# A change to a kernel

A Trainium2 kernel in raw Bass. Each change is traced through the code before it is run; then its result is given, and at the end why.

## The inputs

From the reference program:

~~~python
D_MODEL = 1024
BATCH = 1
SEQ = 512
DEPTH = 2
CHUNK = 64
RMS_EPS = 1e-6
DN_WIDTH = D_MODEL // 2
DN_DHEAD = 128
DN_HEADS = DN_WIDTH // DN_DHEAD
DN_CONV = 4
SA_WIDTH = D_MODEL // 4
SA_DHEAD = 64
SA_HEADS = SA_WIDTH // SA_DHEAD
SA_DKV = SA_DHEAD
IDX_HEADS = 4
IDX_DHEAD = 64
IDX_TOPK_MAX = 256
Q_BLOCK = 128
HG_WIDTH = D_MODEL // 4
HG_DHEAD = 64
HG_HEADS = HG_WIDTH // HG_DHEAD
D_MIX = DN_WIDTH + SA_WIDTH + HG_WIDTH
D_FF = 2816
FFN_CONV = 3
SPLIT_SIZES = (DN_WIDTH, DN_WIDTH, DN_WIDTH, DN_WIDTH, DN_HEADS, DN_HEADS,
               SA_WIDTH, SA_DKV, SA_DKV, IDX_HEADS * IDX_DHEAD, IDX_DHEAD, IDX_HEADS,
               HG_WIDTH, HG_WIDTH, HG_WIDTH, HG_WIDTH)
D_IN = sum(SPLIT_SIZES)
SPLIT_POINTS = tuple(int(p) for p in np.cumsum(SPLIT_SIZES)[:-1])
HEAD_DIM = 64
LRU_WIDTH = D_MODEL // 2
LRU_BLOCKS = LRU_WIDTH // HEAD_DIM
SB_HEADS = D_MODEL // 256
FOX_HEADS = D_MODEL // 256
SB_WIDTH = SB_HEADS * HEAD_DIM
CONV_WIDTH = 4
LRU_C = 8.0
def setup_inputs(seed=0):
    out = dict(first_inputs(seed))
    for name, value in second_inputs(seed + 1).items():
        if name != "x":
            out[name + "_2"] = value
    return out
def setup_inputs(seed=0):
    import zlib
    import numpy as np
    out = dict(_drawn_inputs(seed))
    spreads = {}
    factors = {'hg_lb': 7.337,
     'hg_norm': 2.996,
     'b_fgate_2': 34.216,
     'conv_b_2': 2.889,
     'b_rgate_2': 57.214,
     'b_igate_2': 32.888,
     'g_qk_2': 3.513}
    for name, (base, spread) in spreads.items():
        noise = np.random.default_rng([zlib.crc32(name.encode()), seed]).standard_normal(out[name].shape)
        drawn = base * np.exp(spread * noise) if base else spread * noise
        out[name] = __import__('jax').numpy.asarray(drawn.astype(out[name].dtype))
    for name, factor in factors.items():
        out[name] = (out[name] * factor).astype(out[name].dtype)
    return out
~~~

## The kernel

This version passes the check below. Parts that the changes do not touch are left out, as marked.

~~~python
import math
from contextlib import ExitStack
import concourse.bass as bass
import numpy as np
from concourse import mybir
F32 = mybir.dt.float32
F32R = mybir.dt.float32r
U32 = mybir.dt.uint32
ALU = mybir.AluOpType
AF = mybir.ActivationFunctionType
AX = mybir.AxisListType
P = 128
T = 512
D = 1024
KT = 8
NF = 22
HGROUPS = (6, 6, 5, 5)
# ... lines 18 to 48 left out
    at, out = 0, []
# ... lines 50 to 56 left out
    for g, (at, n) in enumerate(groups):
# ... lines 58 to 61 left out
def slab_plan(parts):
    out = []
    for kind, l, j in parts:
# ... lines 65 to 70 left out
        else:
            up, down, at = ("ffn_w_up", "ffn_w_down", (l,)) if kind == "ffn1" else ("w_ffn_up_2", "w_ffn_down_2", (l, j // 2))
# ... lines 73 to 80 left out
    where, at = {}, 0
# ... lines 82 to 92 left out
for _name, _n in [("ident", P), ("ones", P), ("bones", P), ("cumU", P), ("cumL", P), ("negL", P), ("negU", P),
                  ("mL", P), ("mU", 6 * P), ("negC", P), ("past", P), ("cmask", T), ("one", 1), ("eps", 1),
# ... lines 95 to 98 left out
def constants():
    c = np.zeros((P, NCONST), np.float32)
    def put(name, a):
        at, n = CONSTS[name]
# ... lines 103 to 105 left out
    same = r // 64 == s // 64
    put("ident", r == s)
# ... lines 108 to 114 left out
    put("mL", low[0])
    put("mU", np.concatenate([m.T for m in low], 1))
# ... lines 117 to 123 left out
def pack(inputs, parts):
    a = {k: np.asarray(v) for k, v in inputs.items()}
    plan = slab_plan(parts)
    w = np.zeros((max(len(plan), 1), P, KT, P), np.float32)
    for i, (name, at, k0, kn, runs) in enumerate(plan):
# ... lines 129 to 135 left out
    def put(name, l, v):
        prm[:v.shape[0], where[name, l]:where[name, l] + v.shape[1]] = v
    def cols(v):
        return v.reshape(-1, P).T
    for l in range(LAYERS):
# ... lines 141 to 150 left out
        for name in ("dn_a_log", "dn_dt_bias"):
            put(name, l, np.broadcast_to(a[name][l], (P, 4)))
    put("c_2", 0, cols(a["c_2"][0]))
    gates = np.zeros((LAYERS, P, 8, P), np.float32)
    for l in range(LAYERS):
        for g, name in enumerate(("w_rgate_2", "w_igate_2")):
            for j in range(8):
                s = slice(64 * (j % 2), 64 * (j % 2) + 64)
# ... lines 159 to 167 left out
HALF = (slice(0, T // 2), slice(T // 2, T))
# ... lines 169 to 179 left out
def ready(*tokens):
    return max([t[2] for t in flat(tokens)], default=0.0) + HOP
def width(ap):
    n = 1
    for s in ap.shape[1:]:
        n *= s
    return n
class Queue:
    def __init__(self, sem):
        self.sem, self.count, self.todo, self.met, self.free = sem, 0, [], {}, 0.0
    def add(self, emit, after, us):
        start, waits = self.free, []
        for sem, value, at in flat(after):
            start = max(start, at + HOP)
            if self.met.get(sem.name, 0) < value:
                self.met[sem.name] = value
                waits.append((sem, value))
        self.free = start + us
        self.count += 1
        self.todo.append((waits, emit, self.sem, 1))
        return (self.sem, self.count, self.free)
    def add_dma(self, emit, after, sem, value, us):
        start, waits = self.free, []
        for s, v, at in flat(after):
            start = max(start, at + HOP)
            if self.met.get(s.name, 0) < v:
                self.met[s.name] = v
                waits.append((s, v))
        self.free = start + us
        self.todo.append((waits, emit, sem, 16))
        return (sem, value, self.free + 2.0)
    def add_plain(self, emit, us):
        self.free += us
        self.todo.append(([], emit, None, 0))
# ... lines 214 to 220 left out
class Banks:
# ... lines 222 to 225 left out
    def take(self):
        while not self.idle:
            if self.lender and len(self.lender.idle) > 2:
                return self.lender.idle.pop(0)
            yield None
        return self.idle.pop(0)
    def give(self, bank, *tokens):
        self.home[bank.name].idle.append((bank, list(tokens)))
def program(nc, x, w, prm, cst, gates, ada, out, parts=PARTS):
    where, ncol = column_map()
    plan = slab_plan(parts)
    with ExitStack() as ctx:
        def sb(name, shape, dt=F32, scope=ctx):
            return scope.enter_context(nc.sbuf_tensor(name, shape, dt))
        def sem(name):
            return ctx.enter_context(nc.semaphore(name))
        SP, PE, ACT, DVE, POOL = (Queue(sem(f"s_{n}")) for n in ("sp", "pe", "act", "dve", "pool"))
# ... lines 243 to 247 left out
        hh = sb("hh", [P, KT, T], F32R)
# ... lines 249 to 261 left out
        main, side = Banks(ps[:3]), Banks(ps[3:])
        def C(name, i=0):
            at, n = CONSTS[name]
            return csts[:, at:at + n] if n <= P or name == "cmask" else csts[:, at + i * P:at + (i + 1) * P]
# ... lines 266 to 272 left out
                loaded[0] = sets[0]
        def act(o, i, func, *after, scale=1.0, bias=0.0, accum=None):
            table(func)
            us = 0.09 + width(o) / 1200 + 0.09 * (not isinstance(scale, float)) + 0.09 * (not isinstance(bias, float))
            if accum is None:
                return ACT.add(lambda e: e.activation(o, i, func, bias=bias, scale=scale), after, us)
            return ACT.add(lambda e: e.activation(o, i, func, bias=bias, scale=scale, accum_out=accum), after, us + 0.1)
        def tt(o, a, b, op, *after):
            return DVE.add(lambda e: e.tensor_tensor(o, a, b, op), after, 0.1 + width(o) / 960)
        def stt(o, a, s, b, op0, op1, *after):
            return DVE.add(lambda e: e.scalar_tensor_tensor(o, a, s, b, op0, op1), after, 0.13 + width(o) / 960)
        def ts(o, a, s1, s2, op0, op1, *after):
            if op1 is None:
                return DVE.add(lambda e: e.tensor_scalar(o, a, s1, None, op0), after, 0.13 + width(o) / 1900)
            return DVE.add(lambda e: e.tensor_scalar(o, a, s1, s2, op0, op1), after, 0.13 + width(o) / 1900)
        def vcopy(o, a, *after):
            return DVE.add(lambda e: e.tensor_copy(o, a), after, 0.1 + width(o) / 1200)
        def recip(o, a, *after):
# ... lines 291 to 299 stand in the diff
            us = 0.0
            for o, a, b, _, _ in items:
                n = width(b)
                us += 0.213 * max(n, 256) / 512 if b.dtype == F32R else max(n, a.shape[-1]) / 600
            def emit(e):
                for o, a, b, first, last in items:
                    r = e.matmul(o, a, b, start=first, stop=last)
                return r
            return PE.add(emit, after, us)
        def tr(items, *after):
            def emit(e):
                for o, a, i in items:
                    r = e.transpose(o, a, i)
                return r
            return PE.add(emit, after, 0.11 * len(items))
        def paced(f, n):
            def go(*a, **k):
                yield ready(*a[n:])
# ... lines 318 to 324 stand in the diff
        hfree = [[None, None] for _ in range(KT)]
        hbusy = {}
        have = {}
        live = []
        def need(*keys):
            for k in keys:
                while k not in have:
                    yield None
            return [have[k] for k in keys]
        class Weights:
            loads = splits = uses = 0
            ring = [(whi[i], wlo[i], [[], []]) for i in range(NSPLIT)]
            place = {}
            cut = set()
            held = {}
            landed = {}
            raw_free = {}
            room = []
# ... lines 343 to 359 left out
            def split(self):
# ... lines 361 to 369 left out
                cuts = [slice(0, n // 2), slice(n // 2, n)] if s in self.cut else [slice(0, n)]
                t1 = [act(hi[:, c], r[:, c], AF.Copy, t, free if len(cuts) == 1 else free[i]) for i, c in enumerate(cuts)]
                t2 = [tt(lo[:, c], r[:, c], hi[:, c].bitcast(F32), ALU.subtract, t, a) for c, a in zip(cuts, t1)]
                self.raw_free[s] = t2[-1]
                self.landed[s] = [[t1[0], t1[-1]], t2[-1]]
# ... lines 375 to 395 left out
            def free(self, s, t, early=None):
                hi, lo, _ = self.held.pop(s)
                if s not in self.place:
                    self.ring.append((hi, lo, [early or t, t]))
# ... lines 400 to 407 left out
        def product(bank, slab, rhs_hi, rhs_lo, toks, kts, c, *after):
            _, hi, lo, t_hi, t_lo = slab
            for k in range(kts):
                a = hi[:, k * P:(k + 1) * P]
                mm([(bank[:, c], a, rhs_hi(k)[:, c], k == 0, False), (bank[:, c], a, rhs_lo(k)[:, c], False, False)],
# ... lines 413 to 415 left out
            for k in range(0, kts, 2):
                ks = range(k, min(k + 2, kts))
                t = mm([(bank[:, c], lo[:, i * P:(i + 1) * P], rhs_hi(i)[:, c], False, i == kts - 1) for i in ks], t_lo)
                yield 0.0
            return t
        def project(rhs_hi, rhs_lo, toks, kts):
            bank, free = yield from main.take()
            slab = W.use()
            t = yield from product(bank, slab, rhs_hi, rhs_lo, toks, kts, slice(0, T), free)
# ... lines 425 to 435 left out
        def opening():
            out = []
            for n in range(BEGIN):
# ... lines 439 to 441 left out
                out.append((bank, W.use(), free))
            for h, c in enumerate(HALF):
                for k in range(KT):
                    while htok[k][h] is None:
                        yield None
                    b = slice(k * P, (k + 1) * P)
                    last = k == KT - 1
                    done = []
                    for bank, (_, hi, lo, t_hi, t_lo), free in out:
                        done.append(mm([(bank[:, c], hi[:, b], hh[:, k, c], k == 0, False), (bank[:, c], hi[:, b], hl[:, k, c], False, False),
# ... lines 452 to 461 left out
        def closing(tail, rhs_hi, rhs_lo, toks, kts, evac, then):
            table(AF.Ln)
            main.lender = side
            for n in range(KT - tail):
                bank, t = yield from project(rhs_hi, rhs_lo, toks, kts)
                main.give(bank, evac(n, bank, slice(0, T), None, t))
            slabs = []
            for h, c in enumerate(HALF):
                for n in range(tail):
                    bank, free = yield from main.take()
                    if h == 0:
                        slabs.append(W.use())
# ... lines 474 to 487 left out
                live.append([0.0, then(h)])
# ... lines 489 to 492 left out
        class Stats:
            def __init__(self):
                self.n, self.acc, self.last = [0, 0], [None, None], [None, None]
            def add(self, src, half, *after):
                hs = (0, 1) if half is None else (half,)
                c = slice(0, T) if half is None else HALF[half]
                i = self.n[hs[0]]
                free = [sq_free.get((h, "a" if i == 0 else i % 2)) for h in hs]
                dst = (sqa if i == 0 else sqb[i % 2])[:, c]
                t = act(dst, src, AF.Square, *after, free, scale=1.0 / 32)
                a = t
                if 0 < i < KT - 1:
                    a = ptt(sqa[:, c], dst, sqa[:, c], ALU.add, t, [self.acc[h] for h in hs])
                for h in hs:
                    self.n[h] += 1
                    if i < KT - 1:
                        self.acc[h] = a
                        if i:
                            sq_free[h, i % 2] = a
                    else:
                        self.last[h] = t
                return t
        def rstd(st, h):
# ... lines 516 to 518 left out
            t = mm([(bank[:, c], C("ones"), sqa[:, c], True, False), (bank[:, c], C("ones"), sqb[(KT - 1) % 2][:, c], False, True)],
# ... lines 520 to 523 left out
            return act(rs[:, c], rs[:, c], AF.Exp, t, scale=-0.5)
        def split_hi(i, src, *after, shift=None, half=None):
            c = slice(0, T) if half is None else HALF[half]
            free = hfree[i] if half is None else hfree[i][half]
            if shift is None:
                return act(hh[:, i, c], src, AF.Copy, *after, free)
            return act(hh[:, i, c], src, AF.Identity, *after, free, bias=shift)
        def split_lo(i, src, a, *after, shift=None, half=None):
            c = slice(0, T) if half is None else HALF[half]
# ... lines 533 to 670 left out
        def ffn(kind, l, j, then, beside):
            scope = ExitStack()
            ns = max(HGROUPS) * 2
# ... lines 674 to 704 left out
            def conv(i, tile, bank, t, dst, *after):
                x_ = dx[i]
# ... lines 707 to 816 left out
        def everyone():
            return [(q.sem, q.count, q.free) for q in (PE, ACT, DVE, POOL) if q.count]
        def blocks(ap, n=4):
            return ap.rearrange("p (b c) -> p b c", b=n)
        def spread(ap, n=4):
            return ap.unsqueeze(1).broadcast_to([ap.shape[0], n, ap.shape[1]])
        def B(i):
            return slice(i * P, (i + 1) * P)
        def H(i):
            return slice(64 * i, 64 * i + 64)
        def mixer1(l, then):
# ... lines 828 to 837 left out
            glt = sb(f"glt{l}", [P, 6, 8], F32, scope)
# ... lines 839 to 852 left out
            V, QV, KD, QKT = ([u(6 * h + i) for h in range(4)] for i in range(4))
            WQ = [u(6 * h + 4, 2).rearrange("p a b -> p (a b)") for h in range(4)]
            WORK = [(24, 25, 26, 27), (28, 29, 30, 31), (24, 25, 26, 27), (28, 29, 30, 31)]
# ... lines 856 to 861 left out
            VTOK = NEG[:, 1280:1536].rearrange("p (b d) -> p b d", b=4)
# ... lines 863 to 866 left out
            def conv_in(key, bank, t):
                yield from get(*([conv_free[0]] if conv_free[0] else []))
                b = scaled(XC, bank, slice(0, P), t, evict, *([hv[conv_free[0]]] if conv_free[0] else []))
                main.give(bank, b)
                conv_free[0] = "c" + key
                live.append([ready(b), conv(key, b)])
            def conv(key, b):
# ... lines 874 to 876 left out
                b = yield from xact(dst, XC, AF.Copy, b, arena, scale=w4(3))
                for k in (1, 2, 3):
                    b = yield from xstt(dst[:, k:], XC[:, 0:T - k], w4(3 - k), dst[:, k:], ALU.mult, ALU.add, b)
                hv["c" + key] = b
                if c == 2:
                    qkv = u(6 * h, 3)
                    yield ready(b)
                    hv["qkv", h] = act(qkv, qkv, AF.Silu, *(hv[f"c{x_}{h}"] for x_ in "qkv"))
            def plain(dst, free=arena, func=None, wait=()):
                def go(key, bank, t):
                    yield from get(*wait)
                    a = scaled(dst, bank, slice(0, P), t, free, *(hv[k] for k in wait))
# ... lines 889 to 891 left out
            def ki_in(key, bank, t):
                a = scaled(KI[0:64, :], bank, slice(0, 64), t, arena)
                b = scaled(KI[64:128, :], bank, slice(0, 64), t, arena)
                c = scaled(KB[64:76, :], bank, slice(64, 76), t, arena)
# ... lines 896 to 899 left out
            def kv_in(key, bank, t):
                yield from get("scored", "rows_read")
                a = scaled(KB[0:64, :], bank, slice(0, 64), t, arena)
                b = scaled(KI[64:128, :], bank, slice(64, 128), t, hv["scored"])
                c = scaled(KB[64:128, :], bank, slice(0, 64), t, hv["rows_read"])
                main.give(bank, c)
                hv["k"], hv["v"] = [a, c], b
            evac = {"ki": ki_in, "kv": kv_in}
# ... lines 908 to 918 left out
            def scalars():
# ... lines 920 to 922 left out
                t = tr([(bank[:, b * 12:b * 12 + 12], KB[64:76, B(b)], C("ident")[64:76, 64:76]) for b in range(4)], t, f)
                hv["rows_read"] = t
                t = vcopy(tk[:, :, :], bank[:, 0:48].rearrange("p (b c) -> p b c", b=4), t, arena)
                side.give(bank, t)
                hv["wi"] = ts(wi.rearrange("p (b c) -> p b c", b=4), tk[:, :, 0:4], 1.0 / 16, None, ALU.mult, None, t, arena)
                a = ts(yb[:, :, 0:4], tk[:, :, 4:8], -1.0, None, ALU.mult, None, t, arena)
                b = tt(yb[:, :, 4:8], tk[:, :, 8:12], spread(col("dn_dt_bias", l, 0, 4)), ALU.add, t, arena)
                t = yield from xact(sp[:, :, :], yb[:, :, :], AF.Abs, a, b, arena)
                t = yield from xact(sp[:, :, :], sp[:, :, :], AF.Exp, t, scale=-1.0)
                t = yield from xact(sp[:, :, :], sp[:, :, :], AF.Ln, t, bias=C("one"))
                t = yield from xstt(sp[:, :, :], yb[:, :, :], 0.0, sp[:, :, :], ALU.max, ALU.add, t)
                e = act(ea[:, :], col("dn_a_log", l, 0, 4), AF.Exp, t_in, arena)
                g = yield from xstt(gtok.rearrange("p (b c) -> p b c", b=4), sp[:, :, 4:8], -1.0, spread(ea[:, :]), ALU.mult, ALU.mult, t, e)
                yield ready(g)
                bank, f = yield from side.take()
                p = mm([(bank[:, 0:16], C("cumU"), gtok, True, True), (bank[:, 16:32], C("cumL"), gtok, True, True)], g, f)
                a = ts(gneg, bank[:, 0:16], -1.0, None, ALU.mult, None, p, arena)
                b = tt(gpb.rearrange("p (b c) -> p b c", b=4), bank[:, 0:16].rearrange("p (b c) -> p b c", b=4), sp[:, :, 0:4], ALU.subtract, p, t)
# ... lines 941 to 943 left out
                e = act(beta.rearrange("p (b c) -> p b c", b=4), sp[:, :, 0:4], AF.Exp, t, scale=-1.0)
                hv["tok"] = [g, a, b, c, d, e]
            def scores():
                yield from get("qi0", "qi1", "ki", "wi")
                t0 = DVE.add(lambda e: e.memset(NEG[:, 0:128], 0.0), [arena], 0.2)
                hv["neg", 0] = DVE.add(lambda e: e.memset(NEG[0:64, 64:128], -BIG), [t0], 0.2)
                rl, rfree = [sqa, sqb[0]], [arena, arena]
                tin = [hv["qi0"], hv["qi1"], hv["ki"], hv["wi"]]
                for blk in (3, 2, 1):
                    n = (blk + 1) * P
                    sc = NEG[:, NOFF[blk]:NOFF[blk] + n]
                    for hh in range(4):
                        yield ready(tin)
                        bank, f = yield from side.take()
                        p = mm([(bank[:, 0:n], QI[hh // 2][H(hh % 2), B(blk)], KI[H(hh % 2), 0:n], True, True)], tin, f)
# ... lines 959 to 964 left out
                        else:
                            t = yield from xstt(sc, rl[r][:, 0:n], s, sc, ALU.mult, ALU.add, a, t)
                        rfree[r] = t
                    t = DVE.add(lambda e, s=sc, n=n: e.memset(s[0:64, n - 64:n], BARRED), [t], 0.1)
                    hv["score", blk] = t
                hv["scored"] = [p, rfree]
            def choose(blk):
# ... lines 972 to 975 left out
                for i in range(TOPK // 8):
                    yield ready(t)
                    t = DVE.add(lambda e: e.max(m, sc), [t, arena], us)
                    yield ready(t)
                    t = DVE.add(lambda e: e.match_replace(sc, m, sc, PICKED), [t], us)
                hv["neg", blk] = yield from xts(sc, sc, PICKED, -BIG, ALU.not_equal, ALU.mult, t)
            def dn_head(h):
                v, q, k, Tm = V[h], QV[h], KD[h], QV[h]
                tmp, e1, e2, Um = (u(i) for i in WORK[h])
# ... lines 985 to 991 left out
                for x_, bias in ((k, 0.0), (q, C("lnq"))):
                    t = yield from xact(tmp, x_, AF.Square, tin, t_tmp)
                    yield ready(t)
                    bank, f = yield from side.take()
                    t = mm([(bank[:, :], C("ones"), tmp, True, True)], t, f)
                    t = yield from xact(tmp, bank[:, :], AF.Ln, t, bias=C("eps"))
                    side.give(bank, t)
                    t = yield from xact(tmp, tmp, AF.Exp, t, scale=-0.5, bias=bias)
                    t_tmp = tq = yield from xtt(x_, x_, tmp, ALU.mult, t)
                    if x_ is k:
                        tk_ = t_tmp
                yield ready(tok)
                bank, f = yield from side.take()
                p = mm([(bank[:, B(b)], gtok[:, b * 4 + h:b * 4 + h + 1].broadcast_to([P, P]), C("cumU"), True, True)
                        for b in range(4)], tok, f)
                a = yield from xtt(blocks(e1), spread(C("negL")), blocks(bank[:, :]), ALU.subtract, p, wf)
                b = yield from xtt(blocks(e2), spread(C("negU")), blocks(bank[:, :]), ALU.add, p, wf)
                c = yield from xact(tmp, bank[:, :], AF.Exp, p, a, b, t_tmp)
                side.give(bank, a, b, c)
                for i in range(4):
                    t1 = yield from xact(e1[:, B(i)], e1[:, B(i)], AF.Exp, a, bias=gpb[:, i * 4 + h:i * 4 + h + 1])
# ... lines 1013 to 1019 stand in the diff
                    t2 = yield from xact(e2[:, B(i)], e2[:, B(i)], AF.Exp, b, bias=gneg[:, i * 4 + h:i * 4 + h + 1])
                yield ready(tq, tk_)
                bank, f = yield from side.take()
                p = mm([(bank[:, B(b_)], k[:, B(b_)], q[:, B(b_)], True, True) for b_ in range(4)], tk_, tq, f)
                t_qk = yield from xtt(QKT[h], bank[:, :], e2, ALU.mult, p, t2, arena)
                side.give(bank, t_qk)
                pair = lambda x_, r: x_.rearrange("p (n r c) -> p n r c", r=2, c=64)[:, :, r, :]
# ... lines 1027 to 1035 stand in the diff
                t_U = yield from xact(Um, bank[:, :], AF.Copy, p, wf)
                side.give(bank, t_U)
                hv["dn1", h] = [tk_, d, g, t_qk, tok]
                live.append([0.0, dn_rest(h, tmp, e2)])
# ... lines 1040 to 1054 stand in the diff
                        bank, f = yield from side.take()
                        p = tr([(bank[:, B(b)], Um[:, B(b)], C("ident")) for b in range(4)], t_U, f)
                        t_T = yield from xact(Tm, bank[:, :], AF.Copy, p, y_free)
                        side.give(bank, t_T)
                yield from get(("rest", h))
                t_kd, t_bk, t_bv = hv["rest", h]
                yield ready(t_U, t_bk)
                bank, f = yield from side.take()
                p = mm([(bank[:, B(b)], e2[:, B(b)], Um[:, B(b)], True, True) for b in range(4)], t_U, t_bk, f)
                for r in range(2):
                    t_w = yield from xact(wq[:, :, r, r, :], pair(bank[:, :], r), AF.Copy, p, scale=-1.0)
                side.give(bank, t_w)
                yield ready(t_U, t_bv)
                bank, f = yield from side.take()
                p = mm([(bank[:, B(b)], Um[:, B(b)], bv[:, B(b)], True, True) for b in range(4)], t_U, t_bv, f)
                t_u = yield from xact(V[h], bank[:, :], AF.Copy, p, y_free)
                side.give(bank, t_u)
                hv["work", h] = [p, t_m]
                hv["dn", h] = [d, g, t_qk, t_kd, t_w, t_u]
            def dn_rest(h, tmp, e2):
# ... lines 1075 to 1078 left out
                p = tr([(bank[:, B(b_)], v[:, B(b_)], C("ident")) for b_ in range(4)], tin, f)
                hv["v_read", h] = p
                for i in range(4):
                    t_bv = yield from xact(bv[:, B(i)], bank[:, B(i)], AF.Copy, p, d, g, scale=beta[:, i * 4 + h:i * 4 + h + 1])
# ... lines 1083 to 1085 left out
                p = tr([(bank[:, B(b_)], k[:, B(b_)], C("ident")) for b_ in range(4)], tk_, f)
                for i in range(4):
                    t_kd = yield from xts(KD[h][:, B(i)], bank[:, B(i)], begl[:, i * 4 + h:i * 4 + h + 1], None, ALU.mult, None, p, tok)
                for i in range(4):
                    t_bk = yield from xact(e2[:, B(i)], bank[:, B(i)], AF.Copy, p, t_kd, t_qk, scale=beg[:, i * 4 + h:i * 4 + h + 1])
                side.give(bank, t_kd, t_bk)
                hv["rest", h] = [t_kd, t_bk, t_bv]
            def dn_scan(i):
# ... lines 1094 to 1096 left out
                two = lambda x_: x_.rearrange("p (h v) -> p h v", h=2)
# ... lines 1098 to 1103 left out
                for n in range(8):
                    p_, mine, other, cols = n // 2, H(n % 2), H(1 - n % 2), H(n)
                    if n:
                        yield ready(t_S)
                        bo, f = yield from side.take()
                        p = mm([(bo[:, B(j)], WQ[h][:, B(n)], S[:, j, :], True, True) for j, h in enumerate(hs)], t_S, tin, f)
                        t_u = yield from xtt(uu[mine], two(bo[mine, 0:256]), vv[mine, :, B(p_)], ALU.add, p, u_free[n % 2])
                        a = act(O[other, p_], two(bo[other, 0:256]), AF.Copy, p, t_u, tin)
# ... lines 1112 to 1118 left out
                    if n < 7:
                        p2 = mm([(bk[:, B(j)], KD[h][mine, B(p_)], ur(j), True, True) for j, h in enumerate(hs)], t_u, tin, f)
                    u_free[n % 2] = p = mm([(bk[other, B(2 + j)], QKT[h][mine, cols], ur(j), True, True) for j, h in enumerate(hs)], t_u, tin, f)
                    if n < 7:
                        for j, h in enumerate(hs):
                            if n:
                                t_S = yield from xstt(S[:, j, :], S[:, j, :], glt[:, h, n:n + 1], bk[:, B(j)], ALU.mult, ALU.add, p2, p, t_S)
                            else:
                                t_S = yield from xcopy(S[:, j, :], bk[:, B(j)], p2, p, tin)
                    if n:
                        a = yield from xtt(O[other, p_], two(bk[other, 256:512]), O[other, p_], ALU.add, p, a)
                    else:
                        a = yield from xcopy(O[other, p_], two(bk[other, 256:512]), p, tin)
                    side.give(bk, a, t_S)
                hv["scan", i] = [a, O]
            def dn_out(h):
                (ta, O), = yield from get(("scan", h // 2))
# ... lines 1136 to 1138 left out
                p = tr([(bank[:, B(b)], O[:, b, h % 2, :], C("ident")) for b in range(4)], ta, f)
                sw = lambda x_, r: x_.rearrange("p (n r c) -> p n r c", r=2, c=64)[:, :, r, :]
                for r in range(2):
                    t_o = yield from xact(sw(o, r), sw(bank[:, :], 1 - r), AF.Copy, p)
# ... lines 1143 to 1146 left out
                t = mm([(bank[:, :], C("ones"), tmp, True, True)], t, f)
                t = yield from xact(tmp, bank[:, :], AF.Ln, t, bias=C("eps"), scale=1.0 / P)
                side.give(bank, t)
                t = yield from xact(tmp, tmp, AF.Exp, t, scale=-0.5)
                t = yield from xstt(o, o, col("dn_norm", l), tmp, ALU.mult, ALU.mult, t, t_o)
                yield from get("gates", f"z{h}")
                t = yield from xtt(o, o, z, ALU.mult, t, hv["gates"])
# ... lines 1154 to 1156 left out
            def gates():
                keys = ["z0", "z1", "z2", "z3", "cg0", "cg1"]
                yield from get(*keys)
                for g in (GATE[4], GATE[5], u(38, 2), u(40, 2)):
                    t = yield from xact(g, g, AF.Silu, *(hv[k] for k in keys))
                hv["gates"] = t
            def bounds():
                h0, h1 = col("hg_lb", 0, 0, 2), col("hg_lb", 1, 0, 2)
                lb, rest, lnrest, d = (lbs[:, i, :] for i in range(4))
                t = tt(d, h1, h0, ALU.subtract, t_in, arena)
                a = act(lb, d, AF.Abs, t)
                a = act(lb, lb, AF.Exp, a, scale=-1.0)
                a = act(lb, lb, AF.Ln, a, bias=C("one"))
                b = stt(lnrest, d, 0.0, lb, ALU.max, ALU.add, a)
                b = ts(lnrest, lnrest, -1.0, None, ALU.mult, None, b)
                c = stt(lb, d, 0.0, lb, ALU.min, ALU.subtract, b)
                c = act(lb, lb, AF.Exp, c)
                d = act(rest, lnrest, AF.Exp, b)
                hv["lb"] = [b, c, d]
            def hgrn(j):
                W2 = evict if j else arena
                yield from get("lb", f"cf{j}", f"cq{j}", f"ci{j}")
# ... lines 1179 to 1185 stand in the diff
                if l == 0:
                    t = yield from xstt(KL, f_, 0.0, QL, ALU.min, ALU.subtract, t2, W2)
                    b0 = 0.0
                else:
                    lb, rest, lnrest = (lbs[:, i, j:j + 1] for i in range(3))
                    a = yield from xts(VT, f_, 0.0, None, ALU.min, None, hv[f"cf{j}"], W2)
                    a = yield from xact(VT, VT, AF.Exp, a)
                    b = yield from xts(E, E, lb, lb, ALU.mult, ALU.add, t2, hv["lb"])
                    b = yield from xstt(E, VT, rest, E, ALU.mult, ALU.add, a, b)
                    a = yield from xts(VT, E, 2.0 ** -40, None, ALU.is_lt, None, b)
                    c = yield from xts(KL, VT, 2.0 ** 62 - 1.0, 1.0, ALU.mult, ALU.add, a, W2)
                    b = yield from xtt(E, E, KL, ALU.mult, b, c)
                    b = yield from xact(E, E, AF.Ln, b)
                    b = yield from xstt(E, VT, -62.0 * math.log(2.0), E, ALU.mult, ALU.add, a, b)
                    t = yield from xtt(KL, E, QL, ALU.subtract, b, c, t2)
                    b0 = lnrest
                tB = yield from xscan(Bc, C("cmask"), KL, ALU.mult, ALU.add, t, W2)
                a = yield from xstt(f_, f_, 0.0, QL, ALU.max, ALU.add, t, t2)
                tk_ = yield from xact(f_, f_, AF.Exp, a, hv["lb"], scale=-1.0, bias=b0)
# ... lines 1205 to 1211 stand in the diff
                a = a0 = yield from xtt(QL, k, QL, ALU.mult, a, tk_)
                yield ready(a)
                bank, f = yield from side.take()
                p = tr([(bank[:, B(b)], QL[:, B(b)], C("ident")) for b in range(4)], a, f)
                tkd = yield from xact(KDT, bank[:, :], AF.Copy, p, W2)
                side.give(bank, tkd)
                ql_free = p
                bank, f = yield from side.take()
                p = tr([(bank[:, B(b)], iv[:, B(b)], C("ident")) for b in range(4)], hv[f"ci{j}"], f)
# ... lines 1221 to 1246 stand in the diff
                    bank, f = yield from side.take()
# ... lines 1248 to 1256 stand in the diff
                    nb = T // (2 * m)
                    bv_ = Bc.rearrange("p (n c) -> p n c", n=nb)
                    ref = bv_[:, :, m - 1:m].broadcast_to([P, nb, m])
                    eq = E[:, 0:256].rearrange("p (n c) -> p n c", n=nb)
                    ek = E[:, 256:512].rearrange("p (n c) -> p n c", n=nb)
# ... lines 1262 to 1278 stand in the diff
                yield ready(tA, tqd)
                bank, f = yield from side.take()
# ... lines 1281 to 1289 stand in the diff
                hv["hg", j] = [p, t, tA, tS]
                if j:
                    fetch(l, hv["hg", 1])
            def hgrn_out(j):
                yield from get(("hg", j), f"cg{j}")
                o, tmp = HGQ[j], HGF[j]
                t = yield from xact(tmp, o, AF.Square, hv["hg", j])
                yield ready(t)
                bank, f = yield from side.take()
                t = mm([(bank[:, :], C("bones"), tmp, True, True)], t, f)
                t = yield from xact(tmp, bank[:, :], AF.Ln, t, bias=C("eps"), scale=1.0 / 64)
                side.give(bank, t)
                t = yield from xact(tmp, tmp, AF.Exp, t, scale=-0.5)
                t = yield from xstt(o, o, col("hg_norm", l), tmp, ALU.mult, ALU.mult, t)
                yield from get("gates")
                t = yield from xtt(o, o, GATE[4 + j], ALU.mult, t, hv["gates"])
                yield from get("w_in")
                yield from split_h(6 + j, o, t)
                hv["o", 6 + j] = True
            def values():
                t, = yield from get("v")
                bank, f = yield from side.take()
                p = tr([(bank[:, H(b)], KI[64:128, B(b)], C("ident")[64:128, 64:128]) for b in range(4)], t, f)
                tv = yield from xact(VTOK, bank[:, 0:256].rearrange("p (b d) -> p b d", b=4), AF.Copy, p, arena)
                side.give(bank, tv)
                hv["vtok"] = [tv, p]
            def dsa(jj):
# ... lines 1317 to 1319 left out
                tv = hv["vtok"]
                prf, ptf = hv["scored"], tv
                smf = [arena, arena]
                for blk in range(4):
# ... lines 1324 to 1327 left out
                    for hh in range(2):
                        yield ready(hv["neg", blk], prf)
                        bank, f = yield from side.take()
                        p = mm([(bank[:, 0:n], BQ[jj][H(hh), B(blk)], KB[H(hh), 0:n], True, True)], hv[f"bq{jj}"], hv["k"], f)
                        mx, nb, sm_, ri = (sm[:, 2 * jj + hh, i:i + 1] for i in range(4))
                        pr = PR[hh][:, 0:n]
                        yield ready(p)
                        t = DVE.add(lambda e, o=pr, a=bank[:, 0:n], b=neg, c=mx: e.tensor_tensor_reduce(
                            o, a, b, 1.0, -3.0e38, ALU.add, ALU.max, c), [p, prf, smf[hh], hv["neg", blk]], 0.1 + n / 960)
                        side.give(bank, t)
                        t = yield from xts(nb, mx, -0.125, None, ALU.mult, None, t)
                        t = yield from xact(pr, pr, AF.Exp, t, scale=0.125, bias=nb, accum=sm_)
# ... lines 1340 to 1343 left out
                    for s in range(blk + 1):
                        yield ready(tp_)
                        bank, f = yield from side.take()
                        p = tr([(bank[:, B(hh)], PR[hh][:, B(s)], C("ident")) for hh in range(2)], tp_, f)
                        t = yield from xact(PT, bank[:, 0:256], AF.Copy, p, ptf)
# ... lines 1349 to 1351 left out
                        ptf = p = mm([(bo[H(hh), 0:P], VTOK[:, s, :], PT[:, B(hh)], s == 0, s == blk) for hh in range(2)], t, tv, fo)
                    b = yield from xact(BQ[jj][:, B(blk)], bo[:, 0:P], AF.Copy, p)
# ... lines 1354 to 1357 left out
            for g in (scalars(), scores(), *[dn_scan(i) for i in range(2)],
                      *[dn_head(h) for h in range(4)], choose(3), choose(2), choose(1), hgrn(0), hgrn(1), values(), dsa(0), dsa(1),
                      gates(), *[hgrn_out(j) for j in range(2)], *[dn_out(h) for h in range(4)]):
                live.append([0.0, g])
# ... lines 1362 to 1371 left out
            def evac_y(n, bank, c, half, t):
                d = tt(y[n][:, c], bank[:, c], y[n][:, c], ALU.add, t, ytok[n])
# ... lines 1374 to 1379 left out
            for n in range(KT):
                bank, t = yield from h_project(OUT1[0], 4)
                d = act(y[n], bank[:, :], AF.Copy, t, done)
# ... lines 1383 to 1389 left out
        def mixer2(l, then):
# ... lines 1391 to 1408 left out
            Q = {"s": [u(0), u(1)], "f": [u(2), u(3)]}
            K = {"s": [u(4), u(5)], "f": [u(6), u(7)]}
            VT = {c: u(i, 2).rearrange("p a (b v) -> p (a b) v", b=2) for c, i in (("s", 8), ("f", 10))}
# ... lines 1412 to 1417 left out
            FD = [[u(48), rs[:, :]], [tp[2][:, :], sqa[:, :]]]
# ... lines 1419 to 1421 left out
            def attn_in(key, bank, t):
                c, w_, j = key[0], key[1], int(key[2])
                if w_ == "v":
                    a = act(VR[j], bank[:, :], AF.Copy, t, vr_free[j])
                else:
                    dst = (Q if w_ == "q" else K)[c][j]
                    a = act(dst, bank[:, :], AF.Copy, t, arena, scale=0.125 if key[:2] == "sq" else 1.0)
                main.give(bank, a)
                hv[key] = a
                if w_ == "v":
                    live.append([ready(a), values(c, j)])
                return
                yield
            def values(c, j):
                bank, f = yield from side.take()
                p = tr([(bank[:, B(b)], VR[j][:, B(b)], C("ident")) for b in range(4)], hv[f"{c}v{j}"], f)
                vr_free[j] = p
                a = yield from xact(VT[c][:, :, B(j)], blocks(bank[:, :]), AF.Copy, p, arena)
# ... lines 1440 to 1447 left out
            def lx_in(key, bank, t):
                j = int(key[2])
                w4 = lambda k: col("conv_w_2", l, j * 4 + k)
                b = act(X[j], bank[:, :], AF.Identity, t, arena, scale=w4(3), bias=col("conv_b_2", l, j))
                for k in (1, 2, 3):
                    b = stt(X[j][:, k:], bank[:, 0:T - k], w4(3 - k), X[j][:, k:], ALU.mult, ALU.add, b)
# ... lines 1454 to 1457 left out
            def lg_in(key, bank, t):
                a = act(Y[int(key[2])], bank[:, :], AF.Copy, t, arena)
# ... lines 1460 to 1470 left out
            def decay():
# ... lines 1472 to 1474 left out
                t = act(la, la, AF.Exp, t, scale=-1.0)
                t = act(la, la, AF.Ln, t, bias=C("one"))
                a = ts(c8, v, -1.0, 0.0, ALU.mult, ALU.max, t_in, arena)
                a = tt(n8, c8, la, ALU.add, a, t, arena)
                b = ts(c8, n8, -8.0, None, ALU.mult, None, a)
                c = ts(n8, n8, 8.0, None, ALU.mult, None, a, b)
                hv["decay"] = [b, c]
            def lru_gates(j):
                tx, = yield from get(f"lx{j}")
                t = []
                for i, (dst, b) in enumerate(((R[j], "b_rgate_2"), (I[j], "b_igate_2"))):
                    yield ready(tx, gt)
                    bank, f = yield from side.take()
                    p = mm([(bank[:, :], GW[:, 4 * i + j, :], X[j], True, True)], tx, gt, f)
                    t.append((yield from xts(dst, bank[:, :], col(b, l, j), None, ALU.add, None, p, arena)))
                    side.give(bank, t[i])
                hv["gate", j] = [p, t]
            def lru():
                t, *_ = yield from get(*[("gate", j) for j in range(4)], "decay")
                t = [hv["gate", j] for j in range(4)]
                t1 = yield from xact(u(27, 4), u(27, 4), AF.Sigmoid, t)
                t2 = act(u(31, 4), u(31, 4), AF.Sigmoid, t)
                yield ready(t1)
                ta = [act(A_[j], R[j], AF.Exp, t1, hv["decay"], arena, scale=lam[:, 1, j:j + 1]) for j in range(4)]
                th = [act(R[j], R[j], AF.Tanh, ta[j], scale=lam[:, 2, j:j + 1]) for j in range(4)]
                ti, tv = [], []
# ... lines 1501 to 1534 left out
            def weigh(c, jj, blk, PR, toks, ptf):
                tv = hv[f"{c}t{jj}"]
# ... lines 1537 to 1608 left out
            def fox_norm(w_, j):
                x_, = yield from get(f"f{w_}{j}")
                tmp, x_ = FD[j][w_ == "k"], (Q if w_ == "q" else K)["f"][j]
# ... lines 1612 to 1620 left out
            def fox(jj):
# ... lines 1622 to 1626 left out
                for blk in range(4):
# ... lines 1628 to 1631 left out
                    mx, nb, s_, ri = ([sm[:, 2 * jj + hh, i:i + 1] for hh in two] for i in range(4))
# ... lines 1633 to 1770 left out
def kernel(**inputs):
# ... lines 1772 to 1776 left out
    for name in _NAMES:
        a = np.ascontiguousarray(packed[name])
        arrays[f"in_{name}"] = a
        args.append(nc.dram_tensor(f"in_{name}", a.shape, mybir.dt.from_np(a.dtype), kind="ExternalInput").ap())
    args.append(nc.dram_tensor("out_x", (P, KT, T), F32, kind="ExternalOutput").ap())
# ... lines 1782 to 1785 left out
~~~

## The check

Each version is built for the chip and then run in the instruction-level simulator with its race detector on. The run must end, and the outputs must be finite and agree with the reference within bounds. A version can fail by a data race, a semaphore race, a deadlock, NaN or inf, wrong values, a read of memory that it has not written, or a refusal by the build. The simulator fills memory that was never written with NaN and refuses most reads of bytes that still belong to an earlier tile. The race detector takes semaphore waits and drains, with what follows from them, as order. Queue order serves between TensorE's matmuls and transposes, except in the row-tile case below; on another engine it does not order a compute instruction's write after an earlier compute instruction's read, whatever the distance. It also counts as data races, when nothing orders them, two engines on one PSUM bank and 32-partition quadrant, reads included; two matmuls from different row tiles of one tiling mode into one bank and quadrant; and two Pool instructions in which different Q7 cores both read or both write the same 16 partitions, the cores being counted from each operand's start partition. A wait on an engine's compute instruction covers its earlier compute instructions. Most reads of SBUF or PSUM bytes last written under another tensor's name are refused, padding included.

## Change 1, to the kernel above

~~~diff
--- before.py
+++ after.py
@@ -291,9 +291,13 @@
             return DVE.add(lambda e: e.reciprocal(o, a), after, 0.07 + width(o) / 160)
         def scan(o, d0, d1, op0, op1, *after):
             return DVE.add(lambda e: e.tensor_tensor_scan(o, d0, d1, 0.0, op0, op1), after, 0.13 + width(o) / 960)
-        def pick(o, mask, a, *after):
-            m = mask.unsqueeze(1).broadcast_to([P, o.shape[1], mask.shape[1]]).bitcast(U32)
-            return DVE.add(lambda e: e.copy_predicated(o, m, a), after, 0.13 + width(o) / 960)
+        def pick(o, mask, a, m, up, *after):
+            def part(x_, n):
+                return x_.rearrange("p (b n c) -> p b n c", b=n, c=2 * m)[:, :, :, m * up:m * up + m]
+            o = part(o, 4)
+            a = part(a, 4) if a.shape[-1] == T else a.rearrange("p (b n c) -> p b n c", b=4, c=m)
+            k = part(mask, 1).broadcast_to(o.shape).bitcast(U32)
+            return DVE.add(lambda e: e.copy_predicated(o, k, a), after, 0.13 + width(o) / 960)
         def ptt(o, a, b, op, *after):
             return POOL.add(lambda e: e.tensor_tensor(o, a, b, op), after, 0.15 + width(o) / 470)
         def mm(items, *after):
@@ -318,7 +322,7 @@
                 return f(*a, **k)
             return go
         xact, xtt, xstt, xts, xcopy, xrecip, xscan, xpick = (paced(f, n) for f, n in (
-            (act, 3), (tt, 4), (stt, 6), (ts, 6), (vcopy, 2), (recip, 2), (scan, 5), (pick, 3)))
+            (act, 3), (tt, 4), (stt, 6), (ts, 6), (vcopy, 2), (recip, 2), (scan, 5), (pick, 5)))
         t_prm = SP.add_dma(lambda e: e.dma_start(prms[:, :], prm), [], s_in[0], 16, 1.2)
         xtok = []
         htok = [[None, None] for _ in range(KT)]
@@ -1013,7 +1017,7 @@
                 yield ready(tk_)
                 bank, f = yield from side.take()
                 p = mm([(bank[:, B(b)], k[:, B(b)], k[:, B(b)], True, True) for b in range(4)], tk_, f)
-                t_m = yield from xtt(e1, bank[:, :], e1, ALU.mult, p, t1)
+                t_m = yield from xstt(e1, bank[:, :], -1.0, e1, ALU.mult, ALU.mult, p, t1)
                 side.give(bank, t_m)
                 g = yield from xcopy(glt[:, h, :], tmp[:, 63::64], c, arena)
                 for i in range(4):
@@ -1027,9 +1031,9 @@
                 wq = WQ[h].rearrange("p (n r s c) -> p n r s c", r=2, s=2, c=64)
                 for r in range(2):
                     d = yield from xtt(wq[:, :, r, 1 - r, :], pair(q, r), pair(tmp, r), ALU.mult, tq, c, arena)
-                M, Ym = e1, v
-                t = yield from xstt(blocks(Tm), blocks(M), -1.0, spread(C("mL")), ALU.mult, ALU.mult, t_m, d, p)
-                t_T = yield from xtt(blocks(Tm), blocks(Tm), spread(C("ident")), ALU.add, t)
+                M, Ym = e1, v[:, 0:256]
+                t = yield from xact(blocks(Tm), spread(C("ident")), AF.Copy, d, p)
+                t_T = yield from xpick(Tm, C("mL"), M, 1, 0, t_m, t)
                 yield ready(t_T)
                 bank, f = yield from side.take()
                 p = tr([(bank[:, B(b)], Tm[:, B(b)], C("ident")) for b in range(4)], t_T, f)
@@ -1040,15 +1044,17 @@
                 yield from get(("v_read", h))
                 y_free = hv["v_read", h]
                 for i in range(1, 6):
+                    m = 1 << i
+                    up = lambda b: Um[:, B(b)].rearrange("p (n c) -> p n c", c=2 * m)[:, :, m:2 * m]
                     yield ready(t_U)
                     bank, f = yield from side.take()
-                    p = mm([(bank[:, B(b)], M[:, B(b)], Um[:, B(b)], True, True) for b in range(4)], t_U, t_m, f)
-                    t = yield from xact(Ym, bank[:, :], AF.Copy, p, y_free, scale=-1.0)
+                    p = mm([(bank[:, H(b)], M[:, B(b)], up(b), True, True) for b in range(4)], t_U, t_m, f)
+                    t = yield from xact(Ym, bank[:, 0:256], AF.Copy, p, y_free)
                     side.give(bank, t)
                     yield ready(t)
                     bank, f = yield from side.take()
-                    y_free = p = mm([(bank[:, B(b)], Tm[:, B(b)], Ym[:, B(b)], True, True) for b in range(4)], t, t_T, f)
-                    t_U = yield from xpick(blocks(Um), C("mU", i), blocks(bank[:, :]), p, t_U)
+                    y_free = p = mm([(bank[:, H(b)], Tm[:, B(b)], Ym[:, H(b)], True, True) for b in range(4)], t, t_T, f)
+                    t_U = yield from xpick(Um, C("mU", i), bank[:, 0:256], m, 1, p, t_U)
                     side.give(bank, t_U)
                     if i < 5:
                         yield ready(t_U)
@@ -1179,7 +1185,7 @@
                 f_, q, iv = HGF[j], HGQ[j], HGI[j]
                 E, QL, KL, Bc, VT, KDT, S1 = HW[j]
                 A0, A1 = KDT, iv
-                SS = S1.rearrange("p (n v) -> p n v", n=8)
+                SS = S1[:, 0:448].rearrange("p (v n) -> p v n", n=7)
                 t = yield from xact(E, f_, AF.Abs, hv[f"cf{j}"], W2)
                 t = yield from xact(E, E, AF.Exp, t, scale=-1.0)
                 t2 = yield from xact(QL, E, AF.Ln, t, W2, bias=C("one"))
@@ -1205,7 +1211,8 @@
                 k = f_
                 tq = hv[f"cq{j}"]
                 e = yield from xact(E, Bc, AF.Exp, tB, t)
-                tgl = yield from xcopy(glt[:, 4 + j, :], E[:, 63::64], e, arena)
+                tgl = yield from xcopy(glt[:, 4 + j, 1:], E[:, 127::64], e, arena)
+                tgl = [tgl, DVE.add(lambda e_: e_.memset(glt[:, 4 + j, 0:1], 0.0), [arena], 0.1)]
                 bl = blocks(Bc, 8)
                 a = yield from xtt(blocks(QL, 8), bl[:, :, 63:64].broadcast_to([P, 8, 64]), bl, ALU.subtract, tB, a)
                 a = yield from xact(QL, QL, AF.Exp, a)
@@ -1221,26 +1228,14 @@
                 tv = yield from xact(VT, bank[:, :], AF.Copy, p, t, W2)
                 iv_free = p
                 side.give(bank, tv)
-                z = DVE.add(lambda e: e.memset(SS[:, 0, :], 0.0), [W2], 0.1)
+                gl = yield from xact(QL[:, 0:448].rearrange("p (v n) -> p v n", n=7), glt[:, 4 + j, 0:7].unsqueeze(1).broadcast_to([P, 64, 7]),
+                                     AF.Copy, tgl, ql_free)
                 yield ready(tv, tkd)
-                kv = []
-                for r in range(2):
-                    bank, f = yield from side.take()
-                    ns = range(r, 7, 2)
-                    p = mm([(bank[:, B(n // 2)], KDT[H(r), B(n // 2)], VT[H(r), B(n // 2)], True, True) for n in ns], tkd, tv, f)
-                    kv.append((bank, p))
-                kv_read = [kv[0][1], kv[1][1]]
-                tS = [z, tgl]
-                for n in range(7):
-                    bank, p = kv[n % 2]
-                    t = []
-                    for r in (H(0), H(1)):
-                        c = slice(n // 2 * P + r.start, n // 2 * P + r.stop)
-                        t.append(stt(SS[r, n + 1, :], SS[r, n, :], glt[r, 4 + j, n:n + 1], bank[r, c], ALU.mult, ALU.add, p, tS, W2))
-                    tS = t
-                    yield ready(t)
-                side.give(kv[0][0], tS)
-                side.give(kv[1][0], tS)
+                bank, f = yield from side.take()
+                kv_read = p = mm([(bank[H(hh), 0:448].rearrange("p (v n) -> p v n", n=7)[:, :, n], KDT[H(n % 2), B(n // 2)][:, H(hh)],
+                                   VT[H(n % 2), B(n // 2)][:, H(hh)], True, True) for n in range(7) for hh in range(2)], tkd, tv, f)
+                tS = yield from xscan(S1[:, 0:448], QL[:, 0:448], bank[:, 0:448], ALU.mult, ALU.add, p, gl, W2)
+                side.give(bank, tS)
                 AT = [A0, A1]
                 tA = [None, None]
                 for hh in range(2):
@@ -1248,9 +1243,7 @@
                     p = mm([(bank[:, B(b)], k[H(hh), B(b)], q[H(hh), B(b)], True, True) for b in range(4)], tk_, tq, f)
                     tA[hh] = yield from xtt(blocks(AT[hh]), blocks(bank[:, :]), spread(C("ident")), ALU.mult, p, W2, kv_read if hh == 0 else iv_free)
                     side.give(bank, tA[hh])
-                z1 = DVE.add(lambda e: e.memset(QL, 0.0), [ql_free], 0.5)
-                z2 = DVE.add(lambda e: e.memset(KL, 0.0), [tB], 0.5)
-                pfree = [z1, z2]
+                pfree = [tS, tB]
                 efree = [tgl, a0]
                 for i in range(5, -1, -1):
                     m = 1 << i
@@ -1262,17 +1255,17 @@
                     a = yield from xtt(eq, bv_[:, :, m:2 * m], ref, ALU.subtract, tB, efree)
                     b = yield from xtt(ek, ref, bv_[:, :, 0:m], ALU.subtract, tB, efree)
                     a = yield from xact(E, E, AF.Exp, a, b)
-                    up = lambda x_: x_.rearrange("p (n c) -> p n c", n=nb)[:, :, m:2 * m]
+                    up = q.rearrange("p (n c) -> p n c", n=nb)[:, :, m:2 * m]
                     lo = lambda x_: x_.rearrange("p (n c) -> p n c", n=nb)[:, :, 0:m]
-                    c = yield from xtt(up(QL), up(q), eq, ALU.mult, a, tq, pfree)
+                    c = yield from xtt(QL[:, 0:256].rearrange("p (n c) -> p n c", n=nb), up, eq, ALU.mult, a, tq, pfree)
                     d = yield from xtt(lo(KL), lo(k), ek, ALU.mult, a, tk_, pfree)
                     efree = [c, d]
                     yield ready(d)
                     for hh in range(2):
                         bank, f = yield from side.take()
-                        p = mm([(bank[:, B(b)], KL[H(hh), B(b)], QL[H(hh), B(b)], True, True) for b in range(4)], c, d, f)
+                        p = mm([(bank[:, H(b)], KL[H(hh), B(b)], QL[H(hh), H(b)], True, True) for b in range(4)], c, d, f)
                         pfree = p
-                        tA[hh] = yield from xpick(blocks(AT[hh]), C("mU", i), blocks(bank[:, :]), p, tA[hh])
+                        tA[hh] = yield from xpick(AT[hh], C("mU", i), bank[:, 0:256], m, 1, p, tA[hh])
                         side.give(bank, tA[hh])
                 e = yield from xact(E, Bc, AF.Exp, tB, efree)
                 tqd = yield from xtt(QL, q, E, ALU.mult, e, tq, pfree)
@@ -1281,9 +1274,9 @@
                 items = []
                 for b in range(4):
                     for hh in range(2):
-                        for n in (2 * b, 2 * b + 1):
-                            items.append((bank[H(hh), H(n)], SS[H(hh), n, :], QL[H(hh), H(n)], n == 2 * b, False))
-                        items.append((bank[H(hh), B(b)], VT[:, B(b)][:, H(hh)], AT[hh][:, B(b)], False, True))
+                        items.append((bank[H(hh), B(b)], VT[:, B(b)][:, H(hh)], AT[hh][:, B(b)], True, False))
+                        for n in (2 * b, 2 * b + 1)[b == 0:]:
+                            items.append((bank[H(hh), H(n)], SS[H(hh), :, n - 1], QL[H(hh), H(n)], False, n == 2 * b + 1))
                 p = mm(items, tA, tS, tqd, tv, f)
                 t = yield from xact(q, bank[:, :], AF.Copy, p)
                 side.give(bank, t)
~~~

### Trace

1. Hunks in order.
- `pick` gains `m, up`: it views `o`, `a` and `mask` as 4-D slices of half of each 2m group; `xpick` pacing index 3 becomes 5.
- `dn_head`: `t_m` becomes an `stt` with -1; `Ym` shrinks to `v[:, 0:256]`; `Tm` is built by an ACT identity copy plus `xpick`.
- `dn_head` loop: matmuls write `bank[:, H(b)]` from the strided `up(b)`; `scale=-1.0` leaves the `Ym` copy.
- `hgrn`: `SS` becomes `[P, 64, 7]` over `S1[:, 0:448]`; `glt[:, 4+j]` is filled by a copy of columns 1.. and a memset of column 0.
- `hgrn`: the two-bank `kv` matmuls and the `stt` chain become 14 matmuls into one bank and one `xscan`, with `gl` in `QL[:, 0:448]`.
- The memsets `z1` (`QL`) and `z2` (`KL`) go; `pfree = [tS, tB]`.
- Level loop: `QL[:, 0:256]` packed, matmuls into `H(b)`, new `xpick`.
- Final matmul group reordered, `start` on the `VT` matmul.

2. `pick` shapes. For m=2, up=1: `o` is `[P,4,32,2]`; `bank[:, 0:256]` with b=4, c=2 gives n=32; `part(mask, 1)` is `[P,1,32,2]`, broadcast to `o.shape`. For m=32: n=2 on all three. For `xpick(Tm, C("mL"), M, 1, 0, ...)`, `M` has width T and takes `part(a, 4)`, giving `[P,4,64,1]`. Positional arguments are o, mask, a, m, up, so tokens begin at index 5, as `(pick, 5)` says. Shapes agree.

3. Sign in `dn_head`. `e1` now holds -M. `Tm` was `-M*mL + ident`; now it is the identity with -M placed where `mL` is set, in even columns. `low[0]` is defined in left-out lines, so its support is not checked here. `Ym` was `-(M^T Um)`; now `(-M)^T up(b)` with no scale, the same value on the columns kept. `e1` has no other printed reader.

4. Ordering in `dn_head`. The ACT write to `Tm = QV[h]` overwrites q. Its readers are the `d` products and the matmul `p` on `k, q`; the call lists `d, p`, and DVE's `d` covers `t_qk` and `tq` as earlier DVE work. The `xpick` lists `t_m, t`. In the loop, `Ym` waits on `p, y_free`; the second matmul waits on `t, t_T`; `xpick` on `p, t_U`. Banks are returned with the reader's token. Only `bank[:, 0:256]` is read, which `H(0)..H(3)` fill. Closed.

5. `glt` and `gl`. `E[:, 127::64]` gives columns 127, 191, ..., 511, seven values, into `glt[..., 1:]`, seven wide. So entry n is chunk n's decay for n≥1 and entry 0 is zero. `gl` reads entries 0..6 after `tgl` (both tokens) and writes `QL[:, 0:448]` after `ql_free`, the transpose that read `QL`. The scan computes state = gl*state + kv: at v, n=0 the zero resets it, so element n equals the old `SS[n+1]`. The final group reads `SS[H(hh), :, n-1]`, matching old `SS[n]`, and skips n=0, whose old state was zero. The recurrence holds.

6. The new `kv` matmuls, by hand. All 14 go into one bank in one `mm` call. `emit` issues them back to back; waits precede only the group and the increment follows only the last.
- n=0, hh=0: operands `KDT[H(0)]`, `VT[H(0)]` start at partition 0, K=64; output partitions 0-63, columns 0, 7, 14, ...
- n=0, hh=1: operands at partition 0; output partitions 64-127.
- n=1, hh=0: operands `KDT[H(1)]`, `VT[H(1)]` start at partition 64; output partitions 0-63, columns 1, 8, ...
- n=3, hh=1: partition 64; output 64-127. n=6: partition 0 again.

The Trainium skill, "TensorE: Matmul & The Clock Gate", states that the row of the tile position comes from the operands' start partition and the column from the output's. All 14 are 64×64 tiles, one tiling mode. Does anything separate (n=0, hh=0), row tile 0, from (n=1, hh=0), row tile 64, both writing quadrants 0 and 1 of the same bank? No wait stands between them. The Trainium skill, "PSUM — Partial Sum Buffer", states that different row tiles may not access one bank at once, that software must synchronise them, and that disjoint columns in one bank and quadrant still collide. The check counts exactly this as a data race and withholds queue order across row tiles. The removed code took one bank per `r` with `ns = range(r, 7, 2)`, which kept each row tile in its own bank. The race arises in `hgrn(0)` on every schedule.

7. Values of that bank. Every matmul has `start=True`, which clears bits and not data; nothing accumulates, and columns 0..447 are all written on 128 partitions. The scan would read written data, after `p, gl, W2`. It has one PSUM input.

8. Removed `z2`. `KL` is now written only in `lo(KL)` columns, but the matmul reads `KL[H(hh), B(b)]` whole. Who wrote the rest? The earlier `t = ... (KL, ...)` wrote all of `KL` under the same view in both branches of `l`, with finite log values. Those columns feed output partitions in upper halves of the 2m groups; they stay out of `AT` only if `mU` excludes them, and the mask is in left-out lines. No unwritten read. The wait `tB` survives in `pfree`, ordering `d` after the scan that read `KL`.

9. Removed `z1`. Its wait `ql_free` is now carried by `gl`, then `tS`, then `pfree`. The write `c` to `QL[:, 0:256]` waits on `tS`, the scan that reads `QL`. `QL[H(hh), H(b)]` covers block b's 64 upper columns: nb·m = 256 total, 64 per block. Each hh takes its own bank, so row tiles stay apart here. `AT[0] = KDT` is overwritten after `kv_read`.

10. Final group. For hh=0, b=1: the full-row `VT` matmul starts, clears the bits on quadrants 0-1, and sets them on `B(1)`; the two `SS` matmuls add on `H(2)`, `H(3)`. Block 0's group is finished by then. The 64-row matmuls with hh=0 and hh=1 write different quadrants, and the 128-row matmul belongs to another tiling mode. For b=0 only n=1 runs and carries `stop`.

11. Legality. The 4-D `copy_predicated` operands, the stride-7 PSUM output and the strided stationary `SS` view are new. The Trainium skill does not say that any of them is refused; it describes non-contiguous PSUM patterns as slow. A refusal remains possible but is not shown by the printed lines.

12. Weighing. Step 6 is certain on every schedule and follows from printed lines. A build refusal from step 11 would come earlier but is only possible. The mask-dependent value questions of steps 3 and 8 would show later. The forecast is a data race: matmuls from row tiles 0 and 64 into one PSUM bank and quadrant in the `kv_read` group of `hgrn`.

Verdict before the run: it fails with a data race (chance of passing: 6 in 100).

### Result

The version failed with a data race.

~~~text
PsumBankConflict: PSUM bank conflict (core 0): PE WRITE(ps7) and the earlier PE WRITE(ps7) both use PSUM bank 7, partitions 0-31, and nothing orders them: the earlier instruction is PE instruction #405 and engine PE is only synchronized with PE instructions through #404. PSUM collision: two Tensor Engine matmuls from different row tiles (stationary operands at SBUF partitions 0 and 64, tiling mode 64x64) write the same PSUM bank quadrant (partitions 0-63 and 0-63) without ordering. The PE array runs different row tiles of one tiling mode concurrently; on trn2 this is NRT error 1004 (PSUM_COLLISION) at 4 or more fp32 columns per matmul and silently wrong sums at 1-2 columns.
Prior Instruction I-15772 :  PE Matmult wait:S[s_act]>=90 out=[dt.float32@ps7_set:[[512, 64], [7, 64]]] in=[dt.float32@tp0_set:[[512, 64], [1, 64]], dt.float32@tp1_set:[[512, 64], [1, 64]]] start_tensor_calc=True stop_tensor_calc=True tile_size=(64, 64) tile_position=(0, 0) 
Current Instruction I-15774 :  PE Matmult out=[dt.float32@ps7_set+1:[[512, 64], [7, 64]]] in=[dt.float32@tp0_set+32768:[[512, 64], [1, 64]], dt.float32@tp1_set+32768:[[512, 64], [1, 64]]] start_tensor_calc=True stop_tensor_calc=True tile_size=(64, 64) tile_position=(64, 0) 
~~~

## Trying a fix

Step 6 found it: I-15772 is `n=0, hh=0` at `tile_position=(0, 0)`, I-15774 is `n=1, hh=0` at `(64, 0)`, written at `ps7_set+1`. Both are in one `emit`, with PE synchronized only through #404. The repair puts a completion wait between row tiles, keeping one bank for `xscan`.

~~~diff
--- before.py
+++ after.py
@@ -1233,6 +1233,8 @@
                 yield ready(tv, tkd)
                 bank, f = yield from side.take()
-                kv_read = p = mm([(bank[H(hh), 0:448].rearrange("p (v n) -> p v n", n=7)[:, :, n], KDT[H(n % 2), B(n // 2)][:, H(hh)],
-                                   VT[H(n % 2), B(n // 2)][:, H(hh)], True, True) for n in range(7) for hh in range(2)], tkd, tv, f)
+                kv_read = f
+                for r in range(2):
+                    kv_read = p = mm([(bank[H(hh), 0:448].rearrange("p (v n) -> p v n", n=7)[:, :, n], KDT[H(r), B(n // 2)][:, H(hh)],
+                                       VT[H(r), B(n // 2)][:, H(hh)], True, True) for n in range(r, 7, 2) for hh in range(2)], tkd, tv, f, kv_read)
                 tS = yield from xscan(S1[:, 0:448], QL[:, 0:448], bank[:, 0:448], ALU.mult, ALU.add, p, gl, W2)
                 side.give(bank, tS)
~~~

The first call holds only row tile 0, the second only row tile 64 and waits for the first call's PE count through `Queue.add`. Its token also covers the earlier call, so `xscan` and the `AT[0]` write stay ordered. No extra bank is held, and the wait concerns an instruction already queued, so a deadlock is unlikely. Each start clears bits, not data. The remaining risk is a hidden fault: the masks in left-out lines, or the reordered final accumulation group. Chance of passing: 85 in 100.

The patched version passed the check.

The pass confirms that a wait between the two `mm` calls removes the collision; the patched version was not run on a chip. The patch cures the fault with one added wait and keeps the single bank, the stride-7 output and the one `xscan`. It gives up the overlap of the two row tiles in this group. Passing `f` again as the first `kv_read` is harmless. The printed lines show no other place to mend: the level loop takes a bank per `hh`, and the final group's 64-row matmuls write different quadrants.

## Why change 1 failed

The deciding rule is in the message and in the Trainium skill, "PSUM — Partial Sum Buffer", which agree: two matmuls from different row tiles of one tiling mode must not write one bank and quadrant unsynchronised, and disjoint columns are no exemption. Before the change, one bank per `r` protected these lines.

The fault is real on a chip too (not run): each matmul writes 64 fp32 columns, at or above the 4 for which both sources give error 1004.

The trace in hindsight. The forecast was right, and step 6 decided it: the pair it lists first on each side, (n=0, hh=0) and (n=1, hh=0), is the pair reported.

Step 6's claim that waits precede only the group rested on left-out replay lines; I-15774, the later matmul of the reported pair, printed without a wait, bears it out. That the race arises in `hgrn(0)` is likely, but the message does not name j. Steps 3 and 8 rested on `low`, which is defined in left-out lines; the `put` lines that make `mL` and `mU` from it are printed, so step 8's remark that the mask is in left-out lines holds only for `low`. The patched version keeps those lines and passed, which settles them for the simulator only. Step 1 is wrong in one detail: `pick` slices half of each 2m group out of `a` only when `a` has width T, and a packed `a` of 256 columns is only reshaped, as step 2 reads it. Step 11's doubt is settled: the build accepted the 4-D `copy_predicated`, the stride-7 output and the strided `SS` view. No second fault showed in the run.

To carry over. When a change merges matmuls from several PSUM banks into one, list each matmul's operand start partition and output quadrants. Two row tiles of one tiling mode that share a bank and quadrant need a semaphore wait or a drain between them, even on disjoint columns.
